# A change to a kernel

A Trainium2 kernel in raw Bass. Each change is traced through the code before it is run; then its result is given, and at the end why.

## The inputs

From the reference program:

~~~python
D_MODEL = 1024
BATCH = 1
SEQ = 256
DEPTH = 1
LRU_WIDTH = 1024
LRU_BLOCKS = 16
LRU_BLOCK_W = LRU_WIDTH // LRU_BLOCKS
CONV_WIDTH = 4
LRU_C = 8.0
HEAD_DIM = 64
N_Q_HEADS = 16
N_KV_HEADS = 4
Q_PER_KV = N_Q_HEADS // N_KV_HEADS
ATTN_WIDTH = N_Q_HEADS * HEAD_DIM
KV_WIDTH = N_KV_HEADS * HEAD_DIM
WINDOW = 128
BLOCK = 128
ROPE_THETA = 10000.0
D_FF = 2816
MACARON_SCALE = 0.5
NORM_EPS = 1e-6
MASK_VALUE = -1e30
IN_WIDTH = 2 * LRU_WIDTH + ATTN_WIDTH + 2 * KV_WIDTH + 2 * D_MODEL
IN_SPLITS = (
    LRU_WIDTH,
    2 * LRU_WIDTH,
    2 * LRU_WIDTH + ATTN_WIDTH,
    2 * LRU_WIDTH + ATTN_WIDTH + KV_WIDTH,
    2 * LRU_WIDTH + ATTN_WIDTH + 2 * KV_WIDTH,
    2 * LRU_WIDTH + ATTN_WIDTH + 2 * KV_WIDTH + D_MODEL,
)
DEPTH_2 = 2
CONV_WIDTH_2 = 512
CONV_GROUPS = 8
CONV_K = 3
MLA_HEADS = 8
MLA_Q_LORA = 256
MLA_KV_LORA = 128
MLA_NOPE = 64
MLA_ROPE = 32
MLA_V = 64
MLA_QK = MLA_NOPE + MLA_ROPE
DIL_PATTERNS = ((128, 1), (512, 4), (2048, 16))
DIL_HEADS = 8
def setup_inputs(seed=0):
    out = dict(first_inputs(seed))
    for name, value in second_inputs(seed + 1).items():
        if name != "x":
            out[name + "_2"] = value
    return out
def setup_inputs(seed=0):
    import zlib
    import numpy as np
    out = dict(_drawn_inputs(seed))
    spreads = {}
    factors = {'lru_b_a': 8.0,
     'lru_b_x': 8.0,
     'attn_sinks': 2.697,
     'ffn2_post_g': 3.133,
     'norm_g_2': 4.304,
     'b_gate_2': 4.319,
     'conv_b_2': 25.754,
     'q_a_norm_g_2': 8.0,
     'kv_a_norm_g_2': 8.0,
     'mla_q_norm_g_2': 8.0,
     'mla_k_norm_g_2': 8.0,
     'dil_q_norm_g_2': 30.447,
     'dil_k_norm_g_2': 30.14}
    for name, (base, spread) in spreads.items():
        noise = np.random.default_rng([zlib.crc32(name.encode()), seed]).standard_normal(out[name].shape)
        drawn = base * np.exp(spread * noise) if base else spread * noise
        out[name] = jnp.asarray(drawn.astype(out[name].dtype))
    for name, factor in factors.items():
        out[name] = (out[name] * factor).astype(out[name].dtype)
    return out
~~~

## The kernel

This version passes the check below. Parts that the changes do not touch are left out, as marked.

~~~python
import math
from contextlib import ExitStack
import concourse.bass as bass
import numpy as np
# ... lines 5 to 10 stand in the diff
P = 128
SEQ = 256
TOK = SEQ // P
D = 1024
KD = D // P
D_FF = 2816
FF_STEP = 256
FF_STEPS = D_FF // FF_STEP
LAYERS = 2
TILE = 1024
RAW = 4
WIDE_RING = 48
BASE_SLOTS = 4
TAIL_SLOTS = 4
ROW = 2048
FFN_TAIL = 12864
BIG = 1e33
NEG = -1e30
# ... lines 29 to 48 left out
FFN_TILES = 6 * FF_STEPS
MIX_CHUNKS = 17
MIX_TILES = 4 * MIX_CHUNKS
FFN1_AT = 0
MIX_AT = FFN1_AT + FFN_TILES
FFN2_AT = MIX_AT + MIX_TILES
LAYER_AT = FFN2_AT + FFN_TILES
# ... lines 56 to 60 left out
def slot_windows():
    wins = [(s, 0, ALL_TILES, 0) for s in range(BASE_SLOTS)]
    for s in range(BASE_SLOTS + 4, BASE_SLOTS + 4 + TAIL_SLOTS):
        wins += [(s, 0, MIX_AT + 8, 0), (s, FFN2_AT, layer_at(0) + 4, MIX_AT + 61)]
    wins += [(4, 0, MIX_AT + 32, 0), (5, 0, MIX_AT + 32, 0), (6, 0, MIX_AT + 32, 0), (7, MIX_AT, MIX_AT + 32, MIX_AT),
             (6, MIX_AT + 56, layer_at(0) + 51, MIX_AT + 52), (7, MIX_AT + 56, FFN2_AT + 4, MIX_AT + 52),
# ... lines 67 to 69 left out
        at, after = layer_at(layer), layer_at(layer + 1)
# ... lines 71 to 89 left out
        before = taken.setdefault(p, [])
# ... lines 91 to 113 left out
def At(base, layer=0, per=0):
    return base + layer * per
class Steps:
    def __init__(self, eng, sem):
        self.eng, self.sem, self.n = eng, sem, 0
# ... lines 119 to 147 left out
def block_program(nc, x, x_feat, weights, consts, params1, gains, lru_w, layer_params, gate_bias, out):
    ctx = ExitStack()
    with ctx:
        def sb(name, shape, dt=F32, align=32):
            return ctx.enter_context(nc.sbuf_tensor(name, shape, dt, align_bytes=align))
        def sem(name):
            return ctx.enter_context(nc.semaphore(name))
# ... lines 155 to 159 left out
        y1_hi = sb("y1_hi", [P, KD, SEQ], F32R, ROW)
        y1_lo = sb("y1_lo", [P, KD, SEQ], F32R, ROW)
# ... lines 162 to 169 left out
        ff_scale = sb("ff_scale", [P, 2 * TOK])
# ... lines 171 to 189 left out
        def view(at, *shape):
            n = int(np.prod(shape))
            assert at + n <= ARENA, (at, shape)
            flat = arena[:, at:at + n]
            if len(shape) == 1:
                return flat
            names = "abcd"[:len(shape)]
            return flat.rearrange(f"p ({' '.join(names)}) -> p {' '.join(names)}",
                                  **{n_: s for n_, s in zip(names[:-1], shape[:-1])})
        XB_W = SEQ + CONV1 - 1
        gain_row = view(1024, D)
        lru_blocks = view(0, 2, KD, P)
        par = view(2048, N_B1)
        half_bias = view(2152, 2 * KD)
        c4 = view(2168, KD)
        soft = view(2176, 6, KD)
        sink_exp = view(2224, TOK * Q_HEADS)
        kv_tok = view(2304, TOK, 512)
        q_t = view(3328, KD, SEQ)
        k_t = view(5376, KV_HEADS // 2, SEQ)
        gate_t = view(5888, 2, TOK, D)
        xb = view(9984, KD, XB_W)
        xc = view(12064, KD, SEQ)
        lru_a = view(14112, KD, SEQ)
        lru_i = view(16160, KD, SEQ)
        lru_e = view(18208, KD, SEQ)
        q_tok = view(14112, TOK, D)
        lru_tl = view(9984, KD, SEQ)
        gelu = norm[:, :, :].rearrange("p t (f s) -> p (t f) s", s=SEQ)
# ... lines 219 to 225 stand in the diff
        dil_k = view(6400, 4 * DIL_GROUPS, SEQ)
        mla_v = view(9472, TOK, 512)
        y_feat = view(10496, 4, SEQ)
        ga_t = view(11520, 3, TOK, D)
        qk = view(11520, TOK, 2 * MLA_HEADS, QK)
        qk_sq = view(14592, TOK, 2 * MLA_HEADS, QK)
        mla_t = view(17664, 2 * MLA_HEADS, SEQ)
        conv_in = view(17664 + 1024, 4, SEQ + CONV2 - 1)
        a_c = view(17664, 4, SEQ)
        a_y = view(17664 + 2056, 4, SEQ)
# ... lines 236 to 242 stand in the diff
            return raw[:, p, :] if p < RAW else (probs, probs_t)[p - RAW][:, :]
        def slot(t):
            s = SLOT_OF[t]
            if s < BASE_SLOTS:
                return w_hi[:, s, :], w_lo[:, s, :]
            if s >= BASE_SLOTS + 4:
                return tail_hi[:, s - BASE_SLOTS - 4, :], tail_lo[:, s - BASE_SLOTS - 4, :]
            hi, lo, f = ((y2_hi, y2_lo, 4), (y2_hi, y2_lo, 0), (y1_hi, y1_lo, 4), (y1_hi, y1_lo, 0))[s - BASE_SLOTS]
            return [v[:, f:f + 4, :].rearrange("p f s -> p (f s)") for v in (hi, lo)]
        psum = ctx.enter_context(nc.psum_tensor("psum", [P, 8, 512], F32))
        def gate_bank(i, tok):
            return (0, 1, 3)[(2 * i + tok) % 3]
        def gate_tile(base, i):
            return base + 6 * i - 2 if i else base
        def first_feat(k):
            at = (k % 4) * SEQ
            return norm[:, k // 4, at:at + SEQ]
        def first_pair(q):
            at = (q % 2) * 2 * SEQ
            return norm[:, q // 2, at:at + 2 * SEQ]
        def sums_of(u):
            qt, heads = UNITS1[u]
            lo = qt * Q_HEADS + min(heads)
# ... lines 266 to 271 stand in the diff
            return psum[:, 2 * (fill % 2):2 * (fill % 2) + 2, :]
        def strided(v):
            return v.rearrange("p (a r) -> p r a", r=STRIDE)
        def grouped(v):
            return v.rearrange("p (r a) -> p r a", r=STRIDE)
        def second_half(fill):
            return pair(fill).rearrange("p b n -> p (b n)")
        def wide(b, n):
            return psum[:, b:8, :].rearrange("p b n -> p (b n)")[:, 0:n]
        HEAD_BANKS = [(6, 0, 0), (7, 4, 0), (6, 0, 1), (7, 4, 1)]
        def head_bank(e):
            bank, f0, tok = HEAD_BANKS[e]
            return (psum[:, bank, :].rearrange("p (f q) -> p f q", q=P),
                    (slice(None), slice(f0, f0 + 4), slice(tok * P, (tok + 1) * P)))
        raw_loaded = [sem(f"raw_loaded{i}") for i in range(RAW + 2)]
        pre_loaded = [sem(f"pre_loaded{i}") for i in range(5)]
        gate_done = sem("gate_done")
# ... lines 289 to 291 left out
        weights_used = sem("weights_used")
# ... lines 293 to 300 left out
        bias_loaded = sem("bias_loaded")
        x_ready = sem("x_ready")
        x_stored = sem("x_stored")
        power_set = sem("power_set")
        mean_ready = sem("mean_ready")
        act_step = sem("act_step")
        dve_step = sem("dve_step")
        squares_ready = sem("squares_ready")
        rstd_ready = sem("rstd_ready")
        idle_operand = sem("idle_operand")
        first_rows_done = sem("first_rows_done")
        norm_turned = sem("norm_turned")
        norm_hi = sem("norm_hi")
        norm_lo = sem("norm_lo")
        post_squares = sem("post_squares")
        post_rstd = sem("post_rstd")
        swish_tanh = sem("swish_tanh")
# ... lines 318 to 323 stand in the diff
        dve_freed = sem("dve_freed")
        scores_ready = sem("scores_ready")
        max_ready = sem("max_ready")
        exp_done = sem("exp_done")
        probs_normed = sem("probs_normed")
        sums_inverted = sem("sums_inverted")
        probs_scaled = sem("probs_scaled")
        probs_turned = sem("probs_turned")
        probs_act = sem("probs_act")
        probs_dve = sem("probs_dve")
        values_ready = sem("values_ready")
        values_read = sem("values_read")
        fold_ready = sem("fold_ready")
        abs_exp = sem("abs_exp")
        rope_ready = sem("rope_ready")
        qk_turned = sem("qk_turned")
        q_copied = sem("q_copied")
# ... lines 341 to 348 left out
        half_swish = sem("half_swish")
# ... lines 350 to 391 left out
         F_GA1, F_PL0, F_PL1, F_PA0, F_PA1) = range(19)
        FILLS2 = "AAA" + "AA" + "AAAAAAA" + "VV" + "AVVV" + "VVVVVV" + "VVVVVV"
        FREED = {"A": act_freed, "V": dve_freed}
        def freed(fill, layer=None):
            fills = FILLS1 if layer is None else FILLS2
            who = fills[fill]
            n = fills[:fill + 1].count(who)
            if layer is None:
                return FREED[who], n
            return FREED[who], At(FILLS1.count(who) + n, layer, FILLS2.count(who))
        def fill_of(chunk):
            return chunk if chunk < 3 else chunk + 2
        def chunk_at(base, chunk):
            return base + (4 * chunk if chunk < 3 else 4 * chunk + 3)
        block = ctx.enter_context(nc.Block())
        @block.sync
        def _(sp):
# ... lines 409 to 414 stand in the diff
                if t == 3:
                    for tok in range(TOK):
                        sp.dma_start(res[:, tok, :], x[tok * P:(tok + 1) * P, :]).then_inc(x_loaded[tok], 16)
            done = TOK * (2 + LAYERS)
            sp.wait_ge(x_ready, done + 1)
            sp.dma_start(out[0:P, :], res[:, 0, :]).then_inc(x_stored, 16)
            for h in range(2):
                part = slice(512 * h, 512 * (h + 1))
                sp.wait_ge(x_ready, done + 2 + h)
                sp.dma_start(out[P:2 * P, part], res[:, 1, part]).then_inc(x_stored, 16)
            sp.wait_ge(x_stored, 16 * 3)
        @block.gpsimd
        def _(pool):
            pool.memset(power[:, :], -0.5).then_inc(power_set, 1)
            pool.wait_ge(power_set, 1)
            jobs = 0
            def inverse_root(at, n, width, done, factor=1.0):
# ... lines 432 to 472 left out
        def _(act):
            step = Steps(act, act_step)
            next_tile = 0
            def split_hi(t):
                if FREE_AT[t]:
                    act.wait_ge(weights_used, FREE_AT[t])
                act.wait_ge(raw_loaded[PLACE[t]], 16 * PLACE_COUNT[t])
                act.activation(slot(t)[0], raw_place(t), ACT.Copy).then_inc(hi_ready, 1)
# ... lines 481 to 494 left out
            def post_square(n, tok, last):
                if tok == 0:
                    act.wait_ge(first_rows_done, n + 1)
                else:
                    act.wait_ge(weights_used, last)
                act.activation(norm[:, tok, :], wide(4 + 2 * tok, D), ACT.Square,
                               accum_out=squares[:, 2 + tok:3 + tok]).then_inc(post_squares, 1)
            def x_copy(n, tok):
                for b in range(2):
                    act.wait_ge(norm_turned, 4 * (n - 1) + 2 * tok + b + 1)
                    act.activation(x_hi[:, 4 * b:4 * b + 4, tok * P:(tok + 1) * P],
                                   psum[:, 4 + 2 * tok + b, :].rearrange("p (k s) -> p k s", s=P), ACT.Copy
                                   ).then_inc(norm_hi, 1)
            def first_copy(q):
                act.wait_ge(feat_loaded[q], 16)
                for k in (2 * q, 2 * q + 1):
                    ins = act.activation(x_hi[:, k, :], first_feat(k), ACT.Copy, scale=first_gain[:, k:k + 1])
                ins.then_inc(norm_hi, 1)
            def load_pre(n):
                act.dma_start(pre_rows[n], gains[2 + n, :, :]).then_inc(pre_loaded[n], 16)
            def bank_copies(dst, f0, src, scale, done):
                for b in range(2):
                    act.activation(dst[:, f0 + 2 * b:f0 + 2 * b + 2, :].rearrange("p f s -> p (f s)"),
                                   src[:, 512 * b:512 * (b + 1)], ACT.Copy, scale=scale).then_inc(done, 1)
            def load_gain(n):
                act.dma_start(gain_row, gains[n, :, :]).then_inc(gain_loaded, 16)
            def load_layer(l):
                act.dma_start(lp, layer_params[l, :, :]).then_inc(layer_loaded, 16)
            def swish(f, i, tok, base):
                if tok == 0:
                    act.wait_ge(gate_done, FF_STEPS * f + i + 1)
                else:
                    act.wait_ge(weights_used, gate_tile(base, i) + 4)
                n = 2 * (FF_STEPS * f + i) + tok
                if i:
                    act.wait_ge(half_swish, n - 1)
                else:
# ... lines 532 to 539 stand in the diff
                               ACT.Copy).then_inc(hidden_hi, 1)
            def block1_scales():
                act.wait_ge(params_loaded, 16)
                act.wait_ge(small_loaded, 16)
                step.link(act.activation(soft[:, 0, :], par[:, B_LAM:B_LAM + KD], ACT.Abs))
                act.activation(soft[:, 1, :], soft[:, 0, :], ACT.Exp, scale=-1.0).then_inc(abs_exp, 1)
            def ffn(f, base):
                if f == 1:
                    swish(1, 0, 0, base)
                    refill(base, 2)
                    x_copy(2, 1)
                    load_gain(2)
                    load_layer(0)
                    load_pre(3)
                    refill(base + 1)
                    refill(base + 2)
                    swish(1, 0, 1, base)
                    refill(base + 4)
                    swish(1, 1, 0, base)
                    refill(base + 5)
                    hidden_copy(1, 0, (0, 1))
# ... lines 561 to 568 stand in the diff
                        refill(base + 1, 1)
                        swish(0, 0, tok, base)
                    refill(base + 2)
                    refill(base + 4, 1)
                    hidden_copy(0, 0, (0, 1))
                    refill(base + 5, 1)
                    refill(base + 6, 1)
# ... lines 576 to 593 stand in the diff
                        act.dma_start(par, params1).then_inc(params_loaded, 16)
                    if f == 0 and i == 3:
                        act.dma_start(cst[:, C_MASK1:], consts[:, C_MASK1:]).then_inc(small_loaded, 16)
                    if f == 0 and i == 5:
                        block1_scales()
                        load_gain(0)
                    if f == 0 and i == 7:
                        load_pre(1)
                i = FF_STEPS - 1
                g = gate_tile(base, i)
                refill(g - 2)
                swish(f, i, 0, base)
                refill(g - 2)
                hidden_copy(f, i, (0,))
                refill(g - 1)
                post_square(2 * f, 0, base + FFN_TILES)
                refill(g)
                refill(g, 1)
# ... lines 612 to 617 left out
                hidden_copy(f, i, (1,))
# ... lines 619 to 631 left out
            def probs_copy(u):
# ... lines 633 to 635 left out
                act.activation(probs_t[:, 0:512], psum[:, 4, :], ACT.Copy).then_inc(probs_act, 1)
            def chunk_done(at):
                act.wait_ge(weights_used, at)
# ... lines 639 to 648 left out
            ffn(0, FFN1_AT)
# ... lines 650 to 654 left out
            act.activation(kv_tok, pair(F_KV), ACT.Copy).then_inc(act_freed, 1)
# ... lines 656 to 659 left out
            def scale_probs(u):
                act.wait_ge(sums_inverted, u - UNITS1_BY_DVE + 1)
                for lo, hi, col in rows1[u]:
                    ins = act.activation(probs[:, lo:hi], probs[:, lo:hi], ACT.Copy, scale=sum_recip[:, col:col + 1])
                ins.then_inc(probs_scaled, 1)
            def heads_copy(e):
                v, part = head_bank(e)
                act.wait_ge(values_ready, (1, 2, 4, 6)[e])
                act.activation(y2_hi[part], v, ACT.Copy).then_inc(heads_hi, 1)
# ... lines 669 to 693 left out
            for c in range(2, MIX_CHUNKS - 2):
                t = At(MIX_AT + 4 * c)
                u = c - 6
                if c == 5:
                    act.wait_ge(qk_turned, 1)
                    act.activation(q_t[:, 0:4, :].rearrange("p a s -> p (a s)"), wide(4, 1024), ACT.Copy,
# ... lines 700 to 702 left out
                if c == 7:
                    chunk_done(t)
                    act.activation(gelu[:, 4:8, :], pair(F_GATE1).rearrange("p b (f s) -> p (b f) s", s=SEQ), ACT.Copy
# ... lines 706 to 710 left out
                if c in (2, 3):
                    h = c - 2
                    act.activation(q_tok[:, :, h * 512:(h + 1) * 512], pair(F_Q0 + h), ACT.Copy).then_inc(act_freed, 1)
                if c in (4, 5):
                    h = c - 4
                    act.activation(xb[:, 4 * h:4 * h + 4, CONV1 - 1:XB_W],
                                   pair(F_XB0 + h).rearrange("p b (f s) -> p (b f) s", s=SEQ), ACT.Copy
# ... lines 718 to 725 left out
                if c == 6:
                    act.activation(gelu[:, 0:4, :], pair(F_GATE0).rearrange("p b (f s) -> p (b f) s", s=SEQ), ACT.Copy
# ... lines 728 to 737 left out
                if c == 5:
                    act.wait_ge(qk_turned, 2)
                    act.activation(k_t.rearrange("p a s -> p (a s)"), psum[:, 4, :], ACT.Copy).then_inc(k_copied, 1)
# ... lines 741 to 785 left out
            post_square(1, 0, FFN2_AT)
# ... lines 787 to 793 left out
            post_square(1, 1, FFN2_AT)
            refill(FFN2_AT, 1)
            refill(FFN2_AT, 1)
            pre_square(2, 1)
            refill(FFN2_AT, 1)
            ffn(1, FFN2_AT)
            step.restart()
            for l in range(LAYERS):
# ... lines 802 to 814 left out
                def dil_evict(j):
# ... lines 816 to 820 left out
                    act.activation(z, pair(fill_of(1 + j)), ACT.Copy).then_inc(act_freed, 1)
# ... lines 822 to 828 left out
                def dil_copy(j):
# ... lines 830 to 840 left out
                    act.activation(dst, turned, ACT.Copy, scale=gain).then_inc(dil_copied, 1)
                for c in range(1, LAYER_CHUNKS + 2):
# ... lines 843 to 850 left out
                    if c == 3:
                        chunk_done(t)
                        up = psum[:, 4:8, :].rearrange("p b (h n) -> p (b h) n", n=P)
                        act.activation(qk[:, :, MLA_HEADS:, 0:NOPE],
                                       up[:, :, 0:NOPE].rearrange("p (t h) n -> p t h n", t=TOK), ACT.Copy
                                       ).then_inc(up_copied, 1)
                        act.activation(mla_v.rearrange("p t (h n) -> p (t h) n", n=HEAD), up[:, :, NOPE:P],
                                       ACT.Copy).then_inc(up_copied, 1)
                    if c != 3 and c < LAYER_CHUNKS + 1:
                        chunk_done(t)
                    if c == 1:
# ... lines 862 to 868 left out
                        act.activation(z[:, :, 0:416], pair(0)[:, :, 0:416], ACT.Copy).then_inc(act_freed, 1)
# ... lines 870 to 877 left out
                    if c == 8:
                        act.activation(dil_v[:, 0, :, :], pair(fill_of(c - 1)), ACT.Copy).then_inc(act_freed, 1)
                    if c in (9, 10):
                        low, high = slice(0, SUB), slice(SUB, P)
                        filled = pair(fill_of(c - 1))
                        act.activation(dil_v[(low, high)[c - 9], 1, :, :], filled[low], ACT.Copy)
                        act.activation(dil_v[(high, low)[c - 9], 2, :, :], filled[high], ACT.Copy
# ... lines 885 to 888 left out
                    if c == 13:
                        act.wait_ge(values_ready, At(UB + 3, l, UNITS_LAYER))
                        act.activation(a_c, pair(fill_of(c - 1)).rearrange("p b (f s) -> p (b f) s", s=SEQ), ACT.Copy
# ... lines 892 to 906 left out
                    if c == 2:
                        act.wait_ge(lora_turned, At(1, l, 1))
                        for k in range(3):
                            gain = lp[:, L_QA + k:L_QA + k + 1]
                            act.activation(y2_hi[:, 4 + k, :], wide(4, 1024)[:, k * SEQ:(k + 1) * SEQ], ACT.Copy,
# ... lines 912 to 917 left out
                    if c == 8:
                        for r in range(2):
                            act.wait_ge(mla_turned, At(r + 1, l, 4))
                            act.activation(mla_t[0:QK, 4 * r:4 * r + 4, :].rearrange("p h s -> p (h s)"),
                                           wide((6, 4)[r % 2], 1024)[0:QK, :], ACT.Copy,
# ... lines 923 to 928 left out
                    if c == 8:
                        for r in range(2, 4):
                            act.wait_ge(mla_turned, At(r + 1, l, 4))
                            act.activation(mla_t[0:QK, 4 * r:4 * r + 4, :].rearrange("p h s -> p (h s)"),
                                           wide((6, 4)[r % 2], 1024)[0:QK, :], ACT.Copy,
                                           scale=lp[0:QK, L_GCOL + r // 2:L_GCOL + r // 2 + 1]
                                           ).then_inc(mla_copied, 1)
                    if c == 2:
# ... lines 937 to 943 left out
                        for tok in range(TOK):
                            act.activation(qk[:, tok, 0:MLA_HEADS, :].rearrange("p h n -> p (h n)"),
                                           wide(2 * ((3 + tok) % 2), MLA_HEADS * QK), ACT.Copy).then_inc(act_freed, 1)
                        refill(t + 6)
                    if c == 14:
                        act.wait_ge(values_read, At(2, l, 4))
                        bank_copies(y1_hi, 4, y_feat.rearrange("p f s -> p (f s)"), 0.5, heads_hi)
                    if c == 17:
                        act.wait_ge(ya_ready, At(1, l, 1))
                        act.activation(y1_hi[:, 0:4, :], a_z, ACT.Copy, scale=0.5).then_inc(ya_hi, 1)
# ... lines 954 to 979 left out
        def _(dve):
            step = Steps(dve, dve_step)
            next_tile = 0
            def split_lo(t):
                hi, lo = slot(t)
                dve.wait_ge(hi_ready, t + 1)
                dve.tensor_tensor(lo, raw_place(t), hi.bitcast(F32), ALU.subtract).then_inc(lo_ready, 1)
# ... lines 987 to 992 left out
            def rest(out_, in_, scale, hi):
                return dve.scalar_tensor_tensor(out_, in_, scale, hi.bitcast(F32), ALU.mult, ALU.subtract)
# ... lines 995 to 1016 left out
                                         ALU.mult, ALU.mult).then_inc(pre_scaled, 1)
            def x_rest(n, tok):
                for b in range(2):
                    part = (slice(None), slice(4 * b, 4 * b + 4), slice(tok * P, (tok + 1) * P))
                    dve.wait_ge(norm_hi, norm_count(n, tok, b))
                    dve.tensor_tensor(x_lo[part], psum[:, 4 + 2 * tok + b, :].rearrange("p (k s) -> p k s", s=P),
                                      x_hi[part].bitcast(F32), ALU.subtract).then_inc(norm_lo, 1)
            def first_rest(q):
                dve.wait_ge(norm_hi, norm_count(0, 0, q))
                for k in (2 * q, 2 * q + 1):
                    ins = rest(x_lo[:, k, :], first_feat(k), first_gain[:, k:k + 1], x_hi[:, k, :])
                ins.then_inc(norm_lo, 1)
            def swish_scales(f, tok):
                dve.wait_ge(rstd_ready, 2 * TOK * f + tok + 1)
                root = rstd[:, tok:tok + 1]
                dve.tensor_scalar(ff_scale[:, tok:tok + 1], root, 0.5, None, ALU.mult).then_inc(scale_ready, 1)
                dve.scalar_tensor_tensor(ff_scale[:, TOK + tok:TOK + tok + 1], root, 0.5, root, ALU.mult, ALU.mult
                                         ).then_inc(scale_ready, 1)
# ... lines 1035 to 1051 stand in the diff
                h = 2 * (i % 2)
                dve.tensor_tensor(y1_lo[:, h:h + 2, cols],
                                  psum[:, 2, :].rearrange("p (a s) -> p a s", s=SEQ)[:, :, cols],
                                  y1_hi[:, h:h + 2, cols].bitcast(F32), ALU.subtract).then_inc(hidden_lo, 1)
            def ffn(f, base):
                if f == 1:
                    swiglu(1, 0, (0,))
                    x_rest(2, 1)
                    swish_scales(1, 1)
                    refill(base, 2)
                    refill(base, 2)
                    refill(base + 1)
                    refill(base + 2)
                    swiglu(1, 0, (1,))
                    refill(base + 4)
                    swiglu(1, 1, (0,))
                    refill(base + 5)
                    hidden_rest(1, 0, (0, 1))
                    refill(base + 6)
# ... lines 1071 to 1077 stand in the diff
                        refill(base + 1, 1)
                        swiglu(0, 0, (tok,))
                    refill(base + 2)
                    refill(base + 4, 1)
                    hidden_rest(0, 0, (0, 1))
                    refill(base + 5, 1)
                    refill(base + 6, 1)
# ... lines 1085 to 1100 stand in the diff
                        block1_constants(i - 5)
                i = FF_STEPS - 1
                g = gate_tile(base, i)
                refill(g - 2)
                swiglu(f, i, (0,))
                refill(g - 2)
                hidden_rest(f, i, (0,))
                refill(g - 1)
                post_scale(2 * f, 0)
                post_add(2 * f, 0)
                refill(g)
                refill(g, 1)
                refill(g, 1)
                pre_scale(2 * f + 1, 0)
                swiglu(f, i, (1,))
                refill(g + 2, 1)
                x_rest(2 * f + 1, 0)
                hidden_rest(f, i, (1,))
# ... lines 1119 to 1136 left out
            def probs_copy(u, blocks):
                dve.wait_ge(probs_turned, u)
                if u == 4:
                    dve.tensor_copy(probs_t[:, 0:512], psum[:, 4, :]).then_inc(probs_act, 1)
                n = (blocks - 4) * P
                dve.tensor_copy(probs_t[:, 512:512 + n], psum[:, 5, 0:n]).then_inc(probs_dve, 1)
            def recip_sums(lo, hi):
                step.link(dve.reciprocal(sum_recip[:, lo:hi], scores_sum[:, lo:hi]))
            def rotate(first, second, cos, sin, temps):
# ... lines 1146 to 1151 left out
                step.mark(dve.tensor_tensor(first, tmp[0], tmp[1], ALU.subtract))
# ... lines 1153 to 1181 left out
            ffn(0, FFN1_AT)
# ... lines 1183 to 1219 left out
            def heads_rest(e):
                v, part = head_bank(e)
                dve.wait_ge(heads_hi, e + 1)
                ins = dve.tensor_tensor(y2_lo[part], v, y2_hi[part].bitcast(F32), ALU.subtract)
# ... lines 1224 to 1237 left out
            def lru_scan(half):
# ... lines 1239 to 1246 left out
                step.link(dve.tensor_scalar(flat(y1_hi[:, fs, :]), flat(gelu[:, fs, :]), 0.5, None, ALU.mult))
                rest(y1_lo[:, fs, :], gelu[:, fs, :], 0.5, y1_hi[:, fs, :]).then_inc(lru_lo, 1)
# ... lines 1249 to 1272 left out
            def gated_lru(h, at):
                dve.wait_ge(weights_used, at)
                gated(merged1[:, :, h * 512:(h + 1) * 512], gate_t[:, 0, :, h * 512:(h + 1) * 512], F_PL0 + h
                      ).then_inc(dve_freed, 1)
            def add_product1(h):
                part = slice(h * 512, (h + 1) * 512)
                dve.wait_ge(weights_used, MIX_AT + 4 * (14 + h))
# ... lines 1280 to 1378 left out
            refill(FFN2_AT, 1)
            ffn(1, FFN2_AT)
            step.restart()
            for l in range(LAYERS):
# ... lines 1383 to 1419 left out
                def gate_heads(u, qt, gate, residues=1):
# ... lines 1421 to 1423 left out
                    return dve.tensor_tensor(y, psum[:, 6 + qt, :].rearrange("p (f r a) -> p f r a", f=4, r=residues),
# ... lines 1425 to 1452 left out
                for c in range(1, LAYER_CHUNKS + 2):
# ... lines 1454 to 1462 left out
                    if c == 14:
                        dve.wait_ge(weights_used, t)
# ... lines 1465 to 1469 left out
                    if c == 15:
                        conv2((1, 2))
                        dve.wait_ge(weights_used, t)
# ... lines 1473 to 1483 left out
                    if 17 <= c <= 22:
# ... lines 1485 to 1487 left out
                        dve.wait_ge(weights_used, t)
# ... lines 1489 to 1493 left out
                    if c == 23:
                        dve.wait_ge(weights_used, t)
# ... lines 1496 to 1547 left out
                    if c in (22, 23):
                        dve.wait_ge(weights_used, (t + 2))
# ... lines 1550 to 1586 left out
                    if c == 14:
                        bank_rests(y1_lo, y1_hi, 4, y_feat.rearrange("p f s -> p (f s)"), 0.5, heads_hi, At(4, l, 4),
# ... lines 1589 to 1592 left out
                    if c == 17:
                        dve.wait_ge(ya_hi, At(1, l, 1))
                        rest(y1_lo[:, 0:4, :], a_z, 0.5, y1_hi[:, 0:4, :]).then_inc(ya_lo, 1)
                t = chunk_at(base, LAYER_CHUNKS + 2)
                dve.wait_ge(weights_used, t)
                add_product(1, 1)
                refill(t, 1)
                dve.wait_ge(weights_used, t + 2)
# ... lines 1601 to 1605 left out
                dve.wait_ge(weights_used, t + 4)
# ... lines 1607 to 1613 left out
                if l + 1 < LAYERS:
# ... lines 1615 to 1619 left out
                    dve.wait_ge(weights_used, t + 12)
# ... lines 1621 to 1625 left out
                else:
                    for h in range(2):
                        part = slice(512 * h, 512 * (h + 1))
                        dve.wait_ge(weights_used, t + (10, 12)[h])
                        dve.tensor_tensor(res[:, 1, part], res[:, 1, part], psum[:, 6 + h, :], ALU.add
# ... lines 1631 to 1633 left out
        def _(pe):
# ... lines 1635 to 1657 left out
            def dense(t, xs, ks, width, out_of, first, last):
# ... lines 1659 to 1661 left out
                ins.then_inc(weights_used, 1)
            def one_half(t, tok, xs, ks, width, out_of, first, last):
# ... lines 1664 to 1666 left out
                if tok:
                    ins.then_inc(weights_used, 1)
                return ins
            def dense_features(t, q, out_):
# ... lines 1671 to 1682 left out
                ins.then_inc(weights_used, 1)
            def dense_strided(t, q, out_):
# ... lines 1685 to 1689 left out
                ins.then_inc(weights_used, 1)
            def turn(out_, in_):
                return pe.transpose(out_, in_, ident)
            def turn_norm(n, tok):
                pe.wait_ge(pre_scaled, TOK * (n - 1) + tok + 1)
                for k in range(KD):
                    ins = turn(psum[:, 4 + 2 * tok + k // 4, (k % 4) * P:(k % 4 + 1) * P],
# ... lines 1697 to 1702 left out
                                q == 0, q == 3)
            def gate(f, i, tok, q):
                ins = norm_product(2 * f, gate_tile(At(FFN1_AT, f, FFN2_AT - FFN1_AT), i) + q, tok, q,
                                   psum[:, gate_bank(i, tok), :])
                if tok == 0 and q == 3:
                    ins.then_inc(gate_done, 1)
            def down(f, i, tok, j):
                last = i == FF_STEPS - 1
                if j == 0:
                    pe.wait_ge(hidden_lo, hidden_count(f, i, (tok,) if last else (0, 1)))
                h = 2 * (i % 2)
                t = At(FFN1_AT, f, FFN2_AT - FFN1_AT) + (FFN_TILES - 2 if last else 6 * i + 8) + j
                ins = one_half(t, tok, (y1_hi[:, h:, :], y1_lo[:, h:, :]), (j,), D,
                               lambda tok_, n0, n1: wide(4 + 2 * tok_, D)[:, n0:n1], i == 0 and j == 0, last and j == 1)
                if last and tok == 0 and j == 1:
                    ins.then_inc(first_rows_done, 1)
            def turn_hidden(f, i, toks):
                for tok in toks:
# ... lines 1721 to 1727 stand in the diff
                if f == 0:
                    for q in range(4):
                        for tok in both:
                            gate(0, 0, tok, q)
                    pe.wait_ge(ident_loaded, 16)
                    for q in range(4):
                        for tok in both:
                            if q == 0 and tok == 1:
                                pe.wait_ge(hidden_ready, 1)
                            gate(0, 1, tok, q)
                        if q == 1:
                            turn_hidden(0, 0, both)
                else:
                    for q in range(4):
                        gate(1, 0, 0, q)
                    gate(1, 1, 0, 0)
                    turn_norm(2, 1)
                    gate(1, 1, 0, 1)
                    gate(1, 1, 0, 2)
                    for q in range(4):
                        gate(1, 0, 1, q)
                    gate(1, 1, 0, 3)
                    pe.wait_ge(hidden_ready, TOK * FF_STEPS + 1)
                    for q in range(4):
# ... lines 1752 to 1772 stand in the diff
                for j in range(2):
                    down(f, i - 1, 0, j)
                turn_hidden(f, i, both)
                i = FF_STEPS - 1
                for q in range(4):
                    gate(f, i, 0, q)
                for j in range(2):
                    down(f, i - 1, 0, j)
                turn_hidden(f, i, (0,))
                down(f, i - 2, 1, 0)
                for j in range(2):
                    down(f, i, 0, j)
                down(f, i - 2, 1, 1)
                for q in range(4):
                    gate(f, i, 1, q)
                down(f, i - 1, 1, 0)
                turn_norm(2 * f + 1, 0)
                down(f, i - 1, 1, 1)
                turn_hidden(f, i, (1,))
                first_piece()
                for j in range(2):
                    down(f, i, 1, j)
# ... lines 1795 to 1817 left out
            def warm(n):
                for _ in range(n):
                    pe.matmul(psum[:, 0, 0:SEQ], gate_t[:, 0, 0, 0:P], gate_t[:, 0, 0, 0:SEQ], start=True, stop=True)
# ... lines 1821 to 1834 left out
            def values1(u):
# ... lines 1836 to 1841 left out
                for s in range(qt + 1):
                    for i in range(2):
                        first = (i * (qt + 1) + s) * n
                        ins = pe.matmul(psum[i * HEAD:(i + 1) * HEAD, bank, at:at + n], v_cols(min(heads) + i, s),
                                        probs_t[:, first:first + n], start=s == 0, stop=s == qt)
                ins.then_inc(values_ready, 1)
            def out_products(t, turn_second, n, following):
                def out_of(h):
                    return lambda tok, n0, n1: psum[:, 4 + 2 * tok + h, :]
# ... lines 1851 to 1890 left out
            for c in range(2, MIX_CHUNKS - 1):
# ... lines 1892 to 1908 left out
                for q in range(4):
# ... lines 1910 to 1913 left out
                    if c in (11, 12):
                        h, k = PAIRED[4 * (c - 11) + q]
                        pe.wait_ge(lru_lo, k // 2 + 1)
                        dense(t + q, (y1_hi, y1_lo), (2 * k, 2 * k + 1), 512,
# ... lines 1918 to 1935 left out
                    if c == 5 and q == 1:
                        pe.wait_ge(q_copied, 1)
                        for j in range(2):
                            for tok in range(TOK):
                                ins = turn(psum[:, 4, j * SEQ + tok * P:j * SEQ + (tok + 1) * P],
# ... lines 1941 to 1955 left out
            for l in range(LAYERS):
# ... lines 1957 to 2005 left out
                def head_pair(h, qt, blocks, first):
                    out_ = psum[:, 6 + qt, (h // 2) * P:(h // 2 + 1) * P]
# ... lines 2008 to 2014 left out
                def dil_pair(h, qt, places):
                    out_ = psum[:, 6 + qt, (h // 2) * P:(h // 2 + 1) * P]
# ... lines 2017 to 2051 left out
                for c in range(2, LAYER_CHUNKS):
# ... lines 2053 to 2094 left out
                    if c == 2:
                        pe.wait_ge(*freed(1, l))
                        for tok in range(TOK):
                            if tok:
                                pe.wait_ge(*freed(2, l))
                            for k in range(2):
# ... lines 2101 to 2106 left out
                                if tok:
                                    ins.then_inc(weights_used, 1)
# ... lines 2109 to 2120 left out
                for m in range(3):
                    t = chunk_at(base, LAYER_CHUNKS + m)
                    xs = ((y1_hi, y1_lo), (y1_hi[:, 4:, :], y1_lo[:, 4:, :]), (y2_hi, y2_lo))[m]
# ... lines 2124 to 2139 left out
def weight_tiles(named):
# ... lines 2141 to 2153 left out
    def ffn(w_gu, w_down):
        def gate_up(i):
            a = i * FF_STEP
            chunk(np.concatenate([w_gu[:, a:a + FF_STEP], w_gu[:, D_FF + a:D_FF + a + FF_STEP]], 1), 0)
        def down(i):
            chunk(w_down[i * FF_STEP:(i + 1) * FF_STEP], 0, D, 1)
        gate_up(0)
        for i in range(1, FF_STEPS):
            gate_up(i)
            down(i - 1)
        down(FF_STEPS - 1)
# ... lines 2165 to 2273 left out
~~~

## The check

Each version is built for the chip and then run in the instruction-level simulator with its race detector on. The run must end, and the outputs must be finite and agree with the reference within bounds. A version can fail by a data race, a semaphore race, a deadlock, NaN or inf, wrong values, a read of memory that it has not written, or a refusal by the build. The simulator fills memory that was never written with NaN and refuses most reads of bytes that still belong to an earlier tile.

## Change 1, to the kernel above

~~~diff
--- before.py
+++ after.py
@@ -5,6 +5,7 @@
 from concourse import mybir
 F32 = mybir.dt.float32
 F32R = mybir.dt.float32r
+U16 = mybir.dt.uint16
 ALU = mybir.AluOpType
 ACT = mybir.ActivationFunctionType
 AX = mybir.AxisListType
@@ -219,7 +220,7 @@
         merged1 = view(18208, TOK, D)
         merge_tmp1 = view(14112, TOK, 512)
         ff_t = view(9984, TOK, FF_STEP)
-        ff_a = view(9984 + 512, TOK, FF_STEP)
+        ff_a = view(9984 + 512, 2, TOK, P)
         lp = view(0, N_LP)
         dil_v = view(256, DIL_GROUPS, TOK, 512)
         dil_q = view(3328, 4 * DIL_GROUPS, SEQ)
@@ -236,7 +237,10 @@
         a_z = view(17664, 4, SEQ)
         merged2 = view(17664, TOK, D)
         merge_tmp2 = view(17664 + 2048, TOK, 512)
-        ff_b = view(11008, TOK, FF_STEP)
+        ff_b = view(11008, 2, TOK, P)
+        ff_planes = view(7168, 2 * FF_STEP).bitcast(U16)
+        ff_swapped = view(7680, 2 * FF_STEP).bitcast(U16)
+        ff_joined = view(8192, 2, SEQ)
         pre_rows = [None, view(3328, D), view(2304, D), view(5888, D), view(9472, D)]
         def raw_place(t):
             p = PLACE[t]
@@ -266,6 +270,16 @@
             return lo, lo + len(heads)
         def norm_count(n, tok, b):
             return 4 * n + 2 * tok + b + 1 if n else b + 1
+        def by_transfer(i):
+            return 1 <= i < FF_STEPS - 2
+        def packed_count(f, i):
+            return (FF_STEPS - 3) * f + i
+        def turned_count(f, i, toks):
+            return 4 * f + (1 if i == 0 else i - FF_STEPS + 4) + (toks[0] if len(toks) == 1 else 0)
+        def swap_before(f, i):
+            ahead = (13 if i == 1 else 14) if f == 0 and i < 4 else 17
+            return At(FFN1_AT, f, FFN2_AT - FFN1_AT) + 6 * i - 2 + ahead
+        SWAPS = {swap_before(f, i): packed_count(f, i) for f in range(2) for i in range(1, FF_STEPS - 2)}
         def hidden_count(f, i, toks):
             return (FF_STEPS + 1) * f + i + 1 + (toks[0] if len(toks) == 1 else 0)
         def pair(fill):
@@ -318,6 +332,9 @@
         scale_ready = sem("scale_ready")
         hidden_ready = sem("hidden_ready")
         hidden_turned = sem("hidden_turned")
+        hidden_packed = sem("hidden_packed")
+        hidden_swapped = sem("hidden_swapped")
+        hidden_joined = sem("hidden_joined")
         hidden_hi = sem("hidden_hi")
         hidden_lo = sem("hidden_lo")
         act_freed = sem("act_freed")
@@ -409,6 +426,10 @@
             for t in range(ALL_TILES):
                 if t < KD // 2:
                     sp.dma_start(first_pair(t), x_feat[t, :, :]).then_inc(feat_loaded[t], 16)
+                if t in SWAPS:
+                    sp.wait_ge(hidden_packed, SWAPS[t])
+                    sp.dma_start_transpose(ff_swapped.rearrange("p (b s) -> p b s", s=P), ff_planes
+                                           ).then_inc(hidden_swapped, 16)
                 if PLACE_LAST[t] is not None:
                     sp.wait_ge(lo_ready, PLACE_LAST[t] + 1)
                 sp.dma_start(raw_place(t), weights[t, :, :]).then_inc(raw_loaded[PLACE[t]], 16)
@@ -532,8 +553,24 @@
                     act.wait_ge(scale_ready, 2 * (TOK * f + tok) + 1)
                 act.activation(ff_t[:, tok, :], psum[:, gate_bank(i, tok), 0:FF_STEP], ACT.Tanh,
                                scale=ff_scale[:, tok:tok + 1]).then_inc(swish_tanh, 1)
+            def hidden_pack(f, i):
+                act.wait_ge(hidden_ready, TOK * (FF_STEPS * f + i) + TOK)
+                ff = (ff_a, ff_b)[i % 2].rearrange("p a b c -> p (a b c)").bitcast(U16)
+                act.activation(ff_planes.rearrange("p (h n) -> p h n", h=2), ff.rearrange("p (n h) -> p h n", h=2),
+                               ACT.Copy).then_inc(hidden_packed, 1)
+            def hidden_join(f, i):
+                act.wait_ge(hidden_swapped, 16 * packed_count(f, i))
+                act.wait_ge(hidden_lo, hidden_count(f, i - 1, (0, 1)))
+                act.activation(ff_joined.rearrange("p a b -> p (a b)").bitcast(U16).rearrange("p (n h) -> p h n", h=2),
+                               ff_swapped.rearrange("p (h n) -> p h n", h=2), ACT.Copy).then_inc(hidden_joined, 1)
+            def joined_copy(f, i):
+                act.wait_ge(hidden_joined, packed_count(f, i))
+                if i > 1:
+                    act.wait_ge(weights_used, At(FFN1_AT, f, FFN2_AT - FFN1_AT) + 6 * i - 2)
+                h = 2 * (i % 2)
+                act.activation(y1_hi[:, h:h + 2, :], ff_joined, ACT.Copy).then_inc(hidden_hi, 1)
             def hidden_copy(f, i, toks):
-                act.wait_ge(hidden_turned, hidden_count(f, i, toks))
+                act.wait_ge(hidden_turned, turned_count(f, i, toks))
                 cols = slice(toks[0] * P, (toks[-1] + 1) * P)
                 h = 2 * (i % 2)
                 act.activation(y1_hi[:, h:h + 2, cols], psum[:, 2, :].rearrange("p (a s) -> p a s", s=SEQ)[:, :, cols],
@@ -561,8 +598,8 @@
                     refill(base + 6)
                     refill(base + 7)
                     swish(1, 1, 1, base)
+                    hidden_pack(1, 1)
                     refill(base + 8)
-                    hidden_copy(1, 1, (0, 1))
                     refill(base + 9)
                 else:
                     for tok in range(TOK):
@@ -576,18 +613,25 @@
                     for tok in range(TOK):
                         swish(0, 1, tok, base)
                     refill(base + 7, 1)
+                    hidden_pack(0, 1)
                     refill(base + 8, 1)
-                    hidden_copy(0, 1, (0, 1))
                     refill(base + 9, 1)
                 for i in range(2, FF_STEPS - 1):
                     g = gate_tile(base, i)
                     most = 1 if f == 0 and i < 4 else 2
                     for j in range(4):
                         refill(g + j, most)
+                        if j == 1:
+                            hidden_join(f, i - 1)
+                        if j == 2:
+                            joined_copy(f, i - 1)
                     for tok in range(TOK):
                         swish(f, i, tok, base)
                     refill(g + 4, most)
-                    hidden_copy(f, i, (0, 1))
+                    if by_transfer(i):
+                        hidden_pack(f, i)
+                    else:
+                        hidden_copy(f, i, (0, 1))
                     if i < FF_STEPS - 2:
                         refill(g + 5, most)
                     if f == 0 and i == 2:
@@ -1035,17 +1079,25 @@
             def swiglu(f, i, toks):
                 ff = (ff_a, ff_b)[i % 2]
                 n = TOK * (FF_STEPS * f + i)
+                def halves(v):
+                    return v.rearrange("p (j s) -> p j s", s=P)
                 for tok in toks:
                     dve.wait_ge(swish_tanh, n + tok + 1)
-                    dve.scalar_tensor_tensor(ff[:, tok, :], ff_t[:, tok, :], 1.0, psum[:, gate_bank(i, tok), 0:FF_STEP],
+                    dve.scalar_tensor_tensor(ff[:, :, tok, :], halves(ff_t[:, tok, :]), 1.0,
+                                             halves(psum[:, gate_bank(i, tok), 0:FF_STEP]),
                                              ALU.add, ALU.mult).then_inc(half_swish, 1)
                 for tok in toks:
                     dve.wait_ge(half_swish, n + tok + 1)
                     if i == 0:
                         dve.wait_ge(scale_ready, 2 * (TOK * f + tok) + 2)
-                    dve.scalar_tensor_tensor(ff[:, tok, :], ff[:, tok, :], ff_scale[:, TOK + tok:TOK + tok + 1],
-                                             psum[:, gate_bank(i, tok), FF_STEP:2 * FF_STEP], ALU.mult, ALU.mult
-                                             ).then_inc(hidden_ready, 1)
+                    dve.scalar_tensor_tensor(ff[:, :, tok, :], ff[:, :, tok, :], ff_scale[:, TOK + tok:TOK + tok + 1],
+                                             halves(psum[:, gate_bank(i, tok), FF_STEP:2 * FF_STEP]),
+                                             ALU.mult, ALU.mult).then_inc(hidden_ready, 1)
+            def joined_rest(f, i):
+                dve.wait_ge(hidden_hi, hidden_count(f, i, (0, 1)))
+                h = 2 * (i % 2)
+                dve.tensor_tensor(y1_lo[:, h:h + 2, :], ff_joined, y1_hi[:, h:h + 2, :].bitcast(F32), ALU.subtract
+                                  ).then_inc(hidden_lo, 1)
             def hidden_rest(f, i, toks):
                 dve.wait_ge(hidden_hi, hidden_count(f, i, toks))
                 cols = slice(toks[0] * P, (toks[-1] + 1) * P)
@@ -1071,7 +1123,6 @@
                     refill(base + 7)
                     swiglu(1, 1, (1,))
                     refill(base + 8)
-                    hidden_rest(1, 1, (0, 1))
                     refill(base + 9)
                 else:
                     for tok in range(TOK):
@@ -1085,16 +1136,18 @@
                     swiglu(0, 1, (0, 1))
                     refill(base + 7, 1)
                     refill(base + 8, 1)
-                    hidden_rest(0, 1, (0, 1))
                     refill(base + 9, 1)
                 for i in range(2, FF_STEPS - 1):
                     g = gate_tile(base, i)
                     most = 1 if f == 0 and i < 4 else 2
                     for j in range(4):
                         refill(g + j, most)
+                        if j == 2:
+                            joined_rest(f, i - 1)
                     swiglu(f, i, (0, 1))
                     refill(g + 4, most)
-                    hidden_rest(f, i, (0, 1))
+                    if not by_transfer(i):
+                        hidden_rest(f, i, (0, 1))
                     if i < FF_STEPS - 2:
                         refill(g + 5, most)
                     if f == 0 and i in (5, 6):
@@ -1721,7 +1774,7 @@
                     pe.wait_ge(hidden_ready, TOK * (FF_STEPS * f + i) + tok + 1)
                     for j in range(2):
                         ins = turn(psum[:, 2, j * SEQ + tok * P:j * SEQ + (tok + 1) * P],
-                                   (ff_a, ff_b)[i % 2][:, tok, j * P:(j + 1) * P])
+                                   (ff_a, ff_b)[i % 2][:, j, tok, :])
                 ins.then_inc(hidden_turned, 1)
             def ffn(f, first_piece):
                 both = (0, 1)
@@ -1752,21 +1805,19 @@
                         gate(1, 1, 1, q)
                         if q == 1:
                             turn_hidden(1, 0, both)
-                for tok in both:
-                    down(f, 0, tok, 0)
-                turn_hidden(f, 1, both)
-                for tok in both:
-                    down(f, 0, tok, 1)
+                for j in range(2):
+                    for tok in both:
+                        down(f, 0, tok, j)
                 for i in range(2, FF_STEPS - 2):
+                    pe.wait_ge(hidden_ready, TOK * (FF_STEPS * f + i))
                     for q in range(4):
                         for tok in both:
                             gate(f, i, tok, q)
-                    for tok in both:
-                        down(f, i - 1, tok, 0)
-                    turn_hidden(f, i, both)
-                    for tok in both:
-                        down(f, i - 1, tok, 1)
+                    for j in range(2):
+                        for tok in both:
+                            down(f, i - 1, tok, j)
                 i = FF_STEPS - 2
+                pe.wait_ge(hidden_ready, TOK * (FF_STEPS * f + i))
                 for q in range(4):
                     for tok in both:
                         gate(f, i, tok, q)
~~~

### Trace

1. Hunks in order.
- `U16` is added.
- `ff_a`/`ff_b` become `[P, 2, TOK, P]`, words 10496..11008 and 11008..11520.
- New arena views: `ff_planes` 7168..7680, `ff_swapped` 7680..8192, `ff_joined` 8192..8704.
- New counters `by_transfer`, `packed_count`, `turned_count`, `swap_before`, `SWAPS`, and semaphores `hidden_packed`, `hidden_swapped`, `hidden_joined`.
- SP issues a transposing DMA before certain weight tiles.
- ACT gains `hidden_pack`, `hidden_join`, `joined_copy`; `hidden_copy` remains for i = 0, 9, 10.
- DVE: `swiglu` re-indexed, `joined_rest` added.
- PE: `turn_hidden` re-indexed and dropped for i = 1..8; two `hidden_ready` waits added.

2. Data layout. Per token partition, `ff` holds n = j·256 + tok·128 + s, 512 words or 1024 u16. `hidden_pack` splits `"p (n h)"` into `"p (h n)"`: two 512-element planes. The transfer sees 8 blocks of 128 columns, b = 4h + 2j + tok, and puts block b's column p, row s at `ff_swapped[p, b, s]`. `hidden_join` interleaves the planes at n = j·256 + tok·128 + s, exactly `ff_joined` `[P, 2, SEQ]`, feature on partition. This equals the old bank 2 layout, and both halves return to the right word order.

3. Does ScalarE damage the halves? The copy is u16 to u16 in SBUF through FP32; integers to 65535 are exact and cannot form a NaN. PSUM's narrow-write trap is not involved. The bits survive.

4. Is the transfer legal? The Trainium skill's DMA page asks for HWDGE, a 2-byte dtype, an SBUF destination, partitions in multiples of 16 and 32-byte alignment. SP, u16, SBUF, 128 rows and word offset 7680 (30720 bytes) fit, given an aligned arena. The page names bf16 and fp16, and the transpose moves bits; the builder's acceptance of u16 with a 3-D output is not printed. All transposes are on one stream, SP, so the corruption between streams does not arise; ACT's printed DMAs are plain.

5. Do words 7168..8704 have other owners? `gate_t` is 5888..9984 and `dil_k` 6400..9472. `dil_k` belongs to the layers, after `ffn(1)`. `gate_t` belongs to the mixer; DVE's `gated_lru` reads it before DVE's swiglu(1,1), and `hidden_pack(1,1)` waits for that swiglu. `warm` reads only 5888..6144, and `pre_rows[3]` ends at 6912. `pre_rows[4]` starts at 9472. Where `gate_bias` lands is left out. No printed overlap is live.

6. Counts. There are 8 transfers per ffn (i = 1..8): `packed_count` gives 1..8, then 9..16. `hidden_pack(f,i)` waits 2(11f+i)+2, both tokens of that swiglu. `hidden_join` waits 16·packed_count. PE turns are i = 0, 9, 10a, 10b: `turned_count` gives 4f+1, 4f+2, 4f+3, 4f+4. `hidden_hi` goes copy 0, joined 1..8, copies 9, 10a, 10b, twelve per ffn, as `hidden_count` expects. `hidden_lo` has the same order, because `joined_rest(f,8)` sits in trip i=9 before `hidden_rest(f,9)`.

7. Staging reuse. Can pack(i+1) overwrite planes still being read? ACT's join(i), which waits for the full 16·n, precedes pack(i+1). Can the next transfer overwrite `ff_swapped` during join(i)? SP waits for `hidden_packed` i+1, raised after join(i) on ACT's FIFO. At most one transfer uses `hidden_swapped` at a time, so no partial mix of increments can satisfy a wait. `ff_joined`: join(i) waits `hidden_lo` of i-1, after `joined_rest(i-1)`. The ACT read after the join waits `hidden_joined`. `ff_b` from i=1 is overwritten by swiglu(3), which needs swish(3), later than pack(1) on ACT. All closed.

8. Reuse of y1. `joined_copy(f,i)` for i>1 waits base+6i-2; down(i-2) uses tiles 6i-4 and 6i-3, so the count is exact (i=2: 10; i=8: 46). For i=1 there is no such wait. In f=1, slot 7 is `y1[0:4]`, a weight slot until FFN2_AT+4. Could `joined_copy(1,1)` overwrite it early? Its chain passes swish(1,1,1), which waits `gate_tile(base,1)+4` = FFN2_AT+8, so those four tiles are used. `joined_rest` follows `hidden_hi`.

9. PSUM. Gate banks rotate by three: gate(i,1) reuses the bank of (i-1,0), and gate(i,0) that of (i-2,1). The removed `turn_hidden` carried a wait on swiglu(i-1). The replacement, `pe.wait_ge(hidden_ready, TOK * (FF_STEPS * f + i))`, is 2(11f+i), exactly both tokens of i-1. i=9 has it also, and turn_hidden(9) covers i=10. Bank 2: turn_hidden(9) follows down(0), which waited for `hidden_lo` of i=0. No collision.

10. Does SP's wait on `hidden_packed` close a cycle? ACT must not need tile t=`swap_before` before pack. In ffn1 the printed windows show slots 0..3, 4, 5, 6 and the four tail slots: 11, so tile t becomes free at t-10 uses. For i=1, swap is before 4+13 = 17. ACT's refills up to `refill(base + 7, 1)` give at most 11 (at 1), 12 (at 2), 13, 14, 15, 16. The pack follows, and only then comes `refill(base + 8, 1)`, which asks for 17 at most. For i=2: refills 8 and 9 give at most 17, 18; 10..14 give at most 19..23; swap is before 10+14 = 24. For i=3: refill 15 gives at most 24, 16..20 give at most 25..29; swap is before 30. The early steps are met.

11. One addition to step 10: tile t with 11 slots frees at t-10 uses, so the bound of a refill at 7 allows 17. With the `most=1` argument at 4, 5, 6 and 7 ACT stays at or below 16: after `refill(base + 2)`, with bound 2, the highest tile is at most 12, and four single steps reach at most 16. The body of `refill` is left out; this reading takes its second argument as a cap.

12. Middle and late trips: at g+4, 11 slots reach g+14, below swap g+17; i=4 gives 36 against 39. In f=1 even 12 slots give g+15. The other direction: join(i) needs SP to reach tile g+17, with raw places freed by splits up to about g+12. ACT and DVE have run `refill(g+7)` by then, whose bound is g+17, and DVE's `joined_rest` comes after its own `refill(g+8)`. PE needs down(i-1) and both tokens of swiglu(i) before gate(i+1), but not down(i). Last transfer, i=8: swap at 63, below 66 tiles. No cycle is found.

13. DVE operands: `halves` gives `[P,2,128]` from `ff_t` and one PSUM bank, output `[P,2,128]` with step 256. One tensor input is in PSUM, which VectorE allows. PE reads `[:, j, tok, :]`, contiguous 128. `joined_rest` reads two SBUF inputs starting on the same partition.

14. Weighing. The riskiest access is the transposing DMA and the SP wait in front of tile 17; ACT's refills before the pack end at tile 16 at most, so no cycle is found there. Buffer reuse is closed by ACT order, `hidden_swapped`, `hidden_lo` and `weights_used`. What remains is the builder's taste for the transfer's shape and the unseen body of `refill`. The forecast is a pass.

Verdict before the run: it passes the check (chance of passing: 77 in 100).

### Result

The version passed the check. It also gave the right result on a Trainium2 chip.

## Why change 1 passed

A near version failed with a data race:

~~~text
PsumBankConflict: PSUM bank conflict (core 0): PE WRITE(psum) and the earlier Activation READ(psum) both use PSUM bank 3, partitions 0-31, and nothing orders them: the earlier instruction is Activation instruction #28 and engine PE is only synchronized with Activation instructions through #27.
Prior Instruction I-1174 : ACT Activation wait:S[half_swish]>=1 out=[dt.float32@arena_set+9984:[[21760, 128], [1, 256]]] in=[dt.float32@psum_set+1536:[[4096, 128], [1, 256]], 0, dt.float32@ff_scale_set:[[4, 128], [1, 1]], 0] func=ActivationFunctionType.Tanh  update:S[swish_tanh]++1
[cut]
~~~

From that version to this one:

~~~diff
--- before.py
+++ after.py
@@ -1810,4 +1810,5 @@
                         down(f, 0, tok, j)
                 for i in range(2, FF_STEPS - 2):
+                    pe.wait_ge(hidden_ready, TOK * (FF_STEPS * f + i))
                     for q in range(4):
                         for tok in both:
@@ -1817,4 +1818,5 @@
                             down(f, i - 1, tok, j)
                 i = FF_STEPS - 2
+                pe.wait_ge(hidden_ready, TOK * (FF_STEPS * f + i))
                 for q in range(4):
                     for tok in both:
~~~

The riskiest place is the gate banks. `gate_bank` rotates three banks, so `gate(f, i, 1, q)` overwrites the bank of `(i-1, 0)`. In the passing kernel, `turn_hidden(f, i - 1, both)` stood before those gates, and its `hidden_ready` wait held TensorE until `swiglu(i-1)`, and so the Tanh before it, had finished with the bank. The change removes those turns for i = 1 to 8.

The near version lacked a replacement. Its message names a Tanh reading `psum_set+1536` (bank 3), waiting `half_swish` >= 1 and writing `arena_set+9984`: `swish(0, 1, 0)`. The next user of bank 3 is, by the rotation, `gate(0, 2, 1, 0)`, likely the PE write in the message, which does not name that call.

The line `pe.wait_ge(hidden_ready, TOK * (FF_STEPS * f + i))` waits for 4 at f = 0, i = 2, which is both tokens of `swiglu(0, 1)`. Each swiglu first waits `swish_tanh`, so the Tanh read is ordered too. The second added line does the same for i = 9, and `turn_hidden` covers i = 10. The deciding rule is from the Trainium skill's PSUM page: two engines on one bank and quadrant must be ordered; the message confirms the checker enforces it.

The trace in hindsight. The forecast was right. Step 9 decided it: it derives the bank reuse, sees that the removed turns carried the wait, and finds that the replacement equals "both tokens of i-1". Step 14 ranks the transposing DMA and tile 17 higher, while the near run failed at the bank reuse. Steps 10 to 12 rest on the left-out `refill` body and part of `slot_windows`; step 5 leaves the landing place of `gate_bias` open; step 4 left the build's acceptance of the u16 transpose open. The pass settles all of these for the build and the simulator, and the run on the chip gave the right result.

To carry over. When a change removes TensorE transposes, list the waits they carried and check that each PSUM bank in a rotation still has a wait covering its last ScalarE and VectorE readers before TensorE writes it again.
